# A change to a kernel

A Trainium2 kernel in raw Bass. Each change is traced through the code before it is run; then its result is given, and at the end why.

## The inputs

From the reference program:

~~~python
D_MODEL = 1024
BATCH = 1
SEQ = 256
DEPTH = 1
HEAD_DIM = 64
MOBA_HEADS = 8
DSA_HEADS = 8
N_HEADS = MOBA_HEADS + DSA_HEADS
MIX_WIDTH = N_HEADS * HEAD_DIM
MOBA_WIDTH = MOBA_HEADS * HEAD_DIM
DSA_WIDTH = DSA_HEADS * HEAD_DIM
MOBA_BLOCK = 256
MOBA_TOPK = 3
IDX_HEADS = 4
IDX_DIM = 64
DSA_TOPK_MAX = 256
N_BUCKETS = 32
MAX_DISTANCE = 4096
PEER_HEADS = 8
PEER_NKEYS = 128
PEER_EXPERTS = PEER_NKEYS * PEER_NKEYS
PEER_DKEY = 256
PEER_TOPK = 16
Q_CHUNK = 128
T_CHUNK = 128
EPS = 1e-6
PROJ_SIZES = (MOBA_WIDTH, MOBA_WIDTH, MOBA_WIDTH, DSA_WIDTH, DSA_WIDTH, DSA_WIDTH,
              IDX_HEADS * IDX_DIM, IDX_DIM, IDX_HEADS)
PROJ_WIDTH = 3 * MOBA_WIDTH + 3 * DSA_WIDTH + IDX_HEADS * IDX_DIM + IDX_DIM + IDX_HEADS
DEPTH_2 = 2
N_MIXERS = 2
ROPE_THETA = 10000.0
NORM_EPS = 1e-6
Q_BLOCK = 128
NSA_Q_HEADS = D_MODEL // HEAD_DIM
NSA_KV_HEADS = 4
NSA_GROUP = NSA_Q_HEADS // NSA_KV_HEADS
CMP_BLOCK = 32
CMP_STRIDE = 16
CMP_HIDDEN = 4 * HEAD_DIM
SEL_BLOCK = 64
def setup_inputs(seed=0):
    out = dict(first_inputs(seed))
    for name, value in second_inputs(seed + 1).items():
        if name != "x":
            out[name + "_2"] = value
    return out
def setup_inputs(seed=0):
    import zlib
    import numpy as np
    out = dict(_drawn_inputs(seed))
    spreads = {}
    factors = {'norm_attn': 7.068,
     'norm_ffn': 6.368,
     'norm_final': 7.559,
     'nsa_phi_b1_2': 44.17,
     'nsa_phi_b2_2': 41.144,
     'swa_sinks_2': 12.721,
     'ada_b_2': 3.611,
     'norm_g_2': 2.931,
     'nsa_cmp_pe_2': 4.271}
    for name, (base, spread) in spreads.items():
        noise = np.random.default_rng([zlib.crc32(name.encode()), seed]).standard_normal(out[name].shape)
        drawn = base * np.exp(spread * noise) if base else spread * noise
        out[name] = __import__('jax').numpy.asarray(drawn.astype(out[name].dtype))
    for name, factor in factors.items():
        out[name] = (out[name] * factor).astype(out[name].dtype)
    return out
~~~

## The kernel

This version passes the check below. Parts that the changes do not touch are left out, as marked.

~~~python
from contextlib import ExitStack
import numpy as np
import concourse.bass as bass
from concourse import mybir
F32 = mybir.dt.float32
F32R = mybir.dt.float32r
BF16 = mybir.dt.bfloat16
I32 = mybir.dt.int32
U32 = mybir.dt.uint32
ALU = mybir.AluOpType
ACT = mybir.ActivationFunctionType
AX = mybir.AxisListType.X
P = 128
D = 1024
DB = D // P
T = 256
# ... lines 17 to 30 left out
STREAM = [
# ... lines 32 to 35 left out
    ("nsa", 16),
# ... lines 37 to 39 left out
    ("swa", 10),
# ... lines 41 to 51 left out
NTH_SPLIT = {c: i for i, c in enumerate(SPLIT)}
# ... lines 53 to 56 left out
NTH_BY_DVE = {c: i for i, c in enumerate(BY_DVE)}
NTH_BY_POOL = {c: i for i, c in enumerate(BY_POOL)}
# ... lines 59 to 125 left out
START_AT = {piece: c for c, piece in enumerate(START_ORDER)}
# ... lines 127 to 175 left out
A_ACC2 = {v: i * D for i, v in enumerate([8, 9, 10, 6, 7, 11])}
# ... lines 177 to 180 left out
def two_blocks(nc, a):
    ctx = ExitStack()
    with ctx:
# ... lines 184 to 189 left out
        S = Sem()
# ... lines 191 to 206 left out
        HTL = at("ht_low", "ht", [P, DB, T], F32R)
        HTH = at("ht_high", "hth", [P, DB, T], F32R)
# ... lines 209 to 237 left out
        banks = ctx.enter_context(nc.psum_tensor("banks", [P, 8, 512], F32))
# ... lines 239 to 273 left out
        def y_wait(engine, n, t, hf):
            if t and hf:
                engine.wait_ge(S["chunk_used"], LAST_OF_Y[n] + 1)
# ... lines 277 to 325 left out
        HIDT = A(A_HIDT, T)
        window_rows = [slice(0, 60), slice(HD, HD + 60)]
        SQUARES = A(A_PT, D)
        WIKH, WIKL = narrow[:, 0], narrow[:, 1]
        NARROW_T = A(A_SCORE, T)
        WGH, WGL = narrow[:, 0, :, 0:48], narrow[:, 1, :, 0:48]
        RELU = A(A_RELU, 2, T)
        WG = A(A_WG, DB, 48)
        GATE = A(A_GATE, 2, 48)
        def rel(t, h):
            if t == 0:
                return banks[:, 5 - h % 2, (h % 2) * T + (h // 2) * P:(h % 2) * T + (h // 2 + 1) * P]
            return banks[:, 6 + h % 2, (h // 2) * T:(h // 2 + 1) * T]
        tile = [slice(0, P), slice(P, T)]
        half = [slice(0, HD), slice(HD, P)]
        def plan(kinds, unit0, step0, order=lambda s: 0):
            steps, unit = [], unit0
            for g in range(4):
                for t in range(TT):
                    ks = kinds(g)
                    for n, kind in enumerate(ks):
                        steps.append(dict(kind=kind, unit=unit, t=t, g=g, first=n == 0, last=n == len(ks) - 1))
                    unit += 1
            steps.sort(key=order)
            return [dict(s, n=step0 + i) for i, s in enumerate(steps)]
        att1 = plan(lambda g: ["moba" if g < 2 else "dsa"], 0, 0)
        att2 = plan(lambda g: ["sel", "win", "cmp"], 8, 8, lambda s: (s["g"], s["g"] == 0 and s["last"]))
        att3 = plan(lambda g: ["swa"], 16, 32)
        def width(s):
            return N_CMP if s["kind"] == "cmp" else P * (s["t"] + 1)
        chunk = FIRST_CHUNK
        OUTS = {}
        n_out = 0
        for name, n in [("qk1", 18), ("wq", 16), ("u", NKEYS), ("nsa", 16), ("up2", 32), ("swa", 10), ("up3", 32)]:
            OUTS[name] = n_out
            n_out += n
# ... lines 362 to 368 stand in the diff
            sp.dma_start(cvec[:], a["cvec"]).then_inc(S["c_loaded"], 16)
            sp.dma_start(X[:], a["x"].rearrange("a (t p) d -> p (a t) d", p=P)).then_inc(S["x_loaded"], 16)
            def load_chunk(c, more=0):
                s = c % SLOTS
                sp.wait_ge(S["chunk_used"], more + (c - SLOTS + 1))
                src = a["stream"][c] if isinstance(more, int) else a["stream"][bass.ds(more + c, 1)].rearrange("o p n -> (o p) n")
                sp.dma_start(ring[:, s, :], src).then_inc(S[f"slot{s}"], 16)
            def load_ada(i, slots, used, chunk_of_ada, landed, more=0):
                if used is not None:
                    sp.wait_ge(S["ada_used"], more + used)
                src = a["ada"][chunk_of_ada] if isinstance(more, int) else \
                    a["ada"][bass.ds(more + chunk_of_ada, 1)].rearrange("o p n -> (o p) n")
                sp.dma_start(A(slots[i % 2], D), src).then_inc(S[f"{landed}{i % 2}"], 16)
            for c in range(2 * DB):
                kind, k = START_ORDER[c]
                if c >= STARTS:
                    before, nth = START_ORDER[c - STARTS]
                    sp.wait_ge(S["row_pieces" if before == "row" else "ada_used"], nth + 1)
                sp.dma_start(A(ADA_START[c % STARTS], D), a["ada"][k if kind == "row" else DB + k]).then_inc(S[f"ada1_slot{c % STARTS}"], 16)
            for c in range(SLOTS):
                sp.dma_start(ring[:, c, :], a["stream"][c]).then_inc(S[f"slot{c}"], 16)
            def load_chunks(lo, hi):
                rounds = (hi - lo) // SLOTS
                if rounds:
                    with sp.Fori(0, rounds) as r:
                        for s in range(SLOTS):
                            load_chunk(lo + s, r * SLOTS)
                for c in range(lo + rounds * SLOTS, hi):
                    load_chunk(c)
            for k in range(DB):
                load_chunk(SLOTS + 2 * k)
                if k == 0:
                    sp.wait_ge(S["row_pieces"], 6)
                load_ada(k, ADA_QK1, ADA_BEFORE["qk1"] + k - 1 if k >= 2 else 6, 2 * DB + k, "ada_beside")
                load_chunk(SLOTS + 2 * k + 1)
            def load_ada_att1(k):
# ... lines 405 to 432 left out
            sp.wait_ge(S["chunk_used"], chunk["v"])
# ... lines 434 to 448 left out
            ahead = chunk["nsa"]
# ... lines 450 to 497 left out
        def _(pool):
# ... lines 499 to 518 left out
            low(chunk["nsa"] + 1)
            split_done(2)
            lows(chunk["nsa"] + 2, chunk["phi"])
            pool.memset(A(A_VCC, D + 4 * 2 * N_CMP), 0.0).then_inc(S["cmp_zeroed"], 1)
            lows(chunk["out2"] + HIGHS, chunk["mlp2"])
            lows(chunk["mlp2"] + 1, chunk["mlp2"] + 3)
            low(chunk["swa"] + 1)
            split_done(4)
            lows(chunk["swa"] + 2, chunk["mlp3"])
            lows(chunk["mlp3"] + 1, chunk["mlp3"] + 3)
        @block.tensor
        def _(pe):
            def arrived(c):
                pe.wait_ge(S[f"slot{c % SLOTS}"], 16 * (c // SLOTS + 1))
            def arrived_split(c, more=0):
                if c in NTH_BY_DVE:
                    pe.wait_ge(S["low_by_dve"], more + (NTH_BY_DVE[c] + 1))
                else:
                    pe.wait_ge(S["low_by_pool"], more + (NTH_BY_POOL[c] + 1))
                return WH[:, c % HIGHS, :], WL[:, c % SLOTS, :]
            def passes(out, w, x, start, stop, **kw):
                (wh, wl), (xh, xl) = w, x
                pe.matmul(out, wh, xh, start=start, stop=False, **kw)
                pe.matmul(out, wh, xl, start=False, stop=False, **kw)
                return pe.matmul(out, wl, xh, start=False, stop=stop, **kw)
            def columns_of(w, lo, n):
                return w[0][:, lo:lo + n], w[1][:, lo:lo + n]
            def chunk_blocks(c, out, rhs, more=0, middle=None):
                w = arrived_split(c, more)
                for k in range(DB):
                    if middle and k == DB // 2:
                        middle()
                    m = passes(out, columns_of(w, k * P, P), rhs(k), k == 0, k == DB - 1)
                m.then_inc(S["chunk_used"], 1)
            def out_bank(n, more=None):
                if more is None:
                    if n >= 2:
                        pe.wait_ge(S["out_taken"], n - 2 if n - 2 in PAIRED else n - 1)
                else:
                    pe.wait_ge(S["out_taken"], more + (n - 1))
# ... lines 559 to 573 stand in the diff
                first_pair(chunk[name], OUTS[name], norm)
                for m in range(2, n):
                    chunk_blocks(chunk[name] + m, out_bank(OUTS[name] + m), rhs)
                    for i in range(m + 1) if m == 2 else [m]:
                        between(i)
            def h_rhs(k):
                return HTH[:, k, :], HTL[:, k, :]
            def h_tile(k, t):
                return HTH[:, k, tile[t]], HTL[:, k, tile[t]]
            def norm_transpose(n, between=lambda: None):
                for t in range(TT):
                    if t:
                        between()
                    pe.wait_ge(S["xn_ready"], TT * n + t + 1)
                    for b in range(DB):
                        m = pe.matmul(xt(n, b)[:, tile[t]], (ZN if n == 2 else X)[:, t, b * P:(b + 1) * P], rdiag[:, t, :],
                                      start=True, stop=True)
                        if t == TT - 1 and b % 2:
                            m.then_inc(S["xt_ready"], 1)
            def y_ready(units, k):
                pe.wait_ge(S["y_low_ready"], units + 2 * (k // 2) + 2)
            def wait_high(n, k):
                if k in DVE_BLOCKS:
                    pe.wait_ge(S["hth_by_dve"], 2 * n + DVE_BLOCKS.index(k) + 1)
                else:
                    pe.wait_ge(S["hth_by_act"], 6 * n + ACT_BLOCKS.index(k) + 1)
            def keep_busy(n, bank):
                for _ in range(n):
                    pe.matmul(banks[:, bank, :], ident_b[:], const[:, 0:T].bitcast(BF16), start=True, stop=True)
            def ada_columns(accs, call):
                n = len(accs)
                for b in range(DB):
                    if b in (2, 5) and call in (5, 8, 9, 10):
                        keep_busy(2, 13 - SUM_BANK[call])
                    for v, acc in enumerate(accs):
                        at = b * n + v
                        m = pe.matmul(banks[:, SUM_BANK[call], at:at + 1], acc[:, b * P:(b + 1) * P], ones[:, 0:1],
                                      start=True, stop=True)
                m.then_inc(S["ada_summed"], 1)
            def ada_row_half(accs, bank, hf):
                n = len(accs)
                for v, acc in enumerate(accs):
# ... lines 616 to 629 left out
            def deep(name, chunks, cols, per=1, ready=None, y=None, rows_after=(), bank=0):
                lead = LEAD if y is not None else 0
                for c in range(chunks - lead):
# ... lines 633 to 641 left out
                    m.then_inc(S["chunk_used"], 1)
# ... lines 643 to 645 left out
                for t in range(TT if lead else 0):
                    for k in range(chunks - lead, chunks):
# ... lines 648 to 654 left out
                        if t:
                            m.then_inc(S["chunk_used"], 1)
# ... lines 657 to 664 left out
            def scores(s, keys, queries):
# ... lines 666 to 669 left out
                if kind == "swa":
# ... lines 671 to 675 left out
                outs = [banks[:, 2 * (n % 2) + j % 2, (j // 2) * T:(j // 2) * T + w] for j in range(4)]
                for pair in range(2 if kind == "cmp" else 0):
                    o = banks[:, 2 * (n % 2) + pair, :].rearrange("p (i c) -> p i c", i=2)[:, :, 0:w]
                    pe.matmul(o, Q2[:, 2 * g + pair, tile[t]], KCC[:, g, :, :], start=True, stop=False, skip_group_check=True)
                for j in range(0 if kind == "cmp" else 4):
                    h = 4 * g + j
                    hp = half[h % 2]
                    pe.matmul(outs[j], queries(s, h)[hp, tile[t]], keys(s, h)[hp, 0:w], start=j < 2, stop=False,
                              skip_group_check=True)
                for par in range(2):
# ... lines 686 to 689 left out
                    if kind in ("moba", "dsa"):
                        first = 4 * g + par
                        m = pe.matmul(o, flip, BIAS[:, first:first + 3:2, T - w:T], start=False, stop=kind == "moba",
                                      skip_group_check=True)
                    if kind == "dsa":
                        m = pe.matmul(o, ident_b[:], mask(sel_b[:, t, 0:w]), start=False, stop=True, skip_group_check=True)
                    if kind in ("sel", "win"):
                        m = pe.matmul(last, ident_b[:], mask(mask_b[:, 0, P:T]), start=False, stop=True, skip_group_check=True)
                    if kind == "swa":
                        m = pe.matmul(o, ident_b[:], mask(mask_b[:, 1, T - w:T]), start=False, stop=True, skip_group_check=True)
                    if kind == "cmp":
                        m = pe.matmul(o, ident_b[:], mask(cmp_b[:, t, 0:w]), start=False, stop=True, skip_group_check=True)
# ... lines 702 to 715 left out
            def values(s, vals, shared):
# ... lines 717 to 721 left out
                if s["kind"] == "cmp":
                    for pair in range(2):
                        m = pe.matmul(banks[:, 6 + u % 2, pair * P:(pair + 1) * P], VCC[:, g, pair, :], PT[:, n % 2, 0, 0, :],
                                      start=False, stop=s["last"], skip_group_check=True)
                elif shared:
                    for kt in range(kts):
                        for par in range(2):
                            m = pe.matmul(banks[half[par], 6 + u % 2, 0:T], vals(s, 4 * g, kt), PT[:, n % 2, par::2, kt, :],
                                          start=s["first"] and kt == 0, stop=s["last"] and kt == kts - 1, skip_group_check=True)
                else:
                    for jj in range(2):
                        for kt in range(kts):
                            for j in (2 * jj, 2 * jj + 1):
                                m = pe.matmul(banks[half[j % 2], 6 + u % 2, (j // 2) * P:(j // 2 + 1) * P],
                                              vals(s, 4 * g + j, kt), PT[:, n % 2, j, kt, :],
                                              start=s["first"] and j < 2 and kt == 0, stop=s["last"] and kt == kts - 1,
                                              skip_group_check=True)
                m.then_inc(S["values_done"], 1)
            def attention(steps, keys, queries, vals, beside={}, sums={}, shared=True):
# ... lines 741 to 744 left out
                for i, s in enumerate(steps):
# ... lines 746 to 781 left out
            out = out_bank(OUTS["qk1"])
            for i, k in enumerate(BLOCK_ORDER):
# ... lines 784 to 787 left out
            m.then_inc(S["chunk_used"], 1)
            chunk_blocks(chunk["qk1"] + 1, out_bank(OUTS["qk1"] + 1), h_rhs)
# ... lines 790 to 793 left out
            for m in range(2, 18):
                chunk_blocks(chunk["qk1"] + m, out_bank(OUTS["qk1"] + m), h_rhs)
# ... lines 796 to 800 left out
            pe.wait_ge(S["out_taken"], OUTS["qk1"] + 18)
# ... lines 802 to 831 left out
            pe.wait_ge(S["out_taken"], OUTS["wq"] + 16)
            for t in range(TT):
                for hp in range(16):
# ... lines 835 to 841 left out
                    if t == 1 and hp % 8 == 7:
                        m.then_inc(S["chunk_used"], 1)
                    elif hp % 4 == 3:
                        m.then_inc(S["sk_ready"], 1)
            u0, o0 = chunk["u"], OUTS["u"]
            with pe.Fori(0, WOVEN // SLOTS) as r:
                for s in range(SLOTS):
                    out = out_bank(o0 + s, r * SLOTS)
# ... lines 850 to 860 left out
            def woven(i, more=0):
                out = out_bank(o0 + WOVEN + i, more)
# ... lines 863 to 869 left out
            for j in range(WOVEN + GROUPS // 2, NKEYS):
                chunk_blocks(u0 + j, out_bank(o0 + j), h_rhs)
            v0 = chunk["v"]
            def expert(j, t, first, last, w):
                x = gated(j)
                for hf in range(2):
                    m = passes(y_part(t, hf), (x[:, 0, tile[t]], x[:, 1, tile[t]]), columns_of(w, hf * 512, 512), first, last,
                               skip_group_check=True)
# ... lines 878 to 880 left out
            def experts(j, first, more=0):
# ... lines 882 to 885 left out
                m.then_inc(S["chunk_used"], 1)
# ... lines 887 to 902 left out
            for t in range(TT):
                for j in range(NKEYS - LEAD, NKEYS):
# ... lines 905 to 907 left out
                    if t:
                        m.then_inc(S["chunk_used"], 1)
            def rope(units, u0, raw0, more):
                for i, (raw, kind, par) in enumerate(units):
                    u = u0 + i
                    pe.wait_ge(S["out_taken"], raw0 + raw + 1)
# ... lines 914 to 926 left out
            def roped_product(name, n, units, u0, norm, beside={}):
                by = {}
                for i, u in enumerate(units):
                    by.setdefault(u[0], []).append((i, u))
                def between(m):
                    for i, u in by.get(m - 1, []):
                        rope([u], u0 + i, OUTS[name], 0)
# ... lines 934 to 936 left out
                for m in (n - 1,):
                    for i, u in by.get(m, []):
                        rope([u], u0 + i, OUTS[name], 0)
            def mlp(name, norm):
                c0, o0, h0 = chunk["mlp" + name], OUTS["up" + name], 32 * (int(name) - 2)
                def up(c, n, more=None):
                    chunk_blocks(c, out_bank(n, more), h_rhs, more=0 if more is None else more * 2)
# ... lines 944 to 950 left out
                def down(c, j, first=False, more=0):
# ... lines 952 to 955 left out
                    m.then_inc(S["chunk_used"], 1)
                first_pair(c0, o0, norm)
                for j in range(4):
                    up(c0 + 2 + 2 * j, o0 + 2 + j)
                    down(c0 + 3 + 2 * j, j, first=j == 0)
                with pe.Fori(0, 6) as r:
                    for j in range(4, 8):
                        up(c0 + 2 + 2 * j, o0 + 2 + j, more=r * 4)
                        down(c0 + 3 + 2 * j, j, more=r * 4)
                for j in range(30, 32):
                    up(c0 + 28 + j, o0 + j)
                for t in range(TT):
                    for j in range(32 - LEAD, 32):
                        w = arrived_split(c0 + 32 + j)
                        pe.wait_ge(S["hidden_ready"], h0 + j + 1)
                        m = down_tile(w, j, t, False, j == 31)
                        if t:
                            m.then_inc(S["chunk_used"], 1)
# ... lines 974 to 982 left out
            roped_product("nsa", 16, ROPES2, 0, 2, beside={13: narrow_gates})
            def half_sum(hf):
                for b in range(4 * hf, 4 * hf + 4):
                    at = T + b
                    m = pe.matmul(banks[:, SUM_BANK[7], at:at + 1], A(A_ACC2[8], D)[:, b * P:(b + 1) * P], ones[:, 0:1], start=False, stop=True,
                                  skip_group_check=True)
# ... lines 989 to 994 left out
            pe.wait_ge(S["out_taken"], OUTS["nsa"] + 16)
            deep("nsa_v", 4, 512, per=2, bank=6)
            def phi_hidden():
# ... lines 998 to 1000 left out
                for q in range(4):
# ... lines 1002 to 1004 left out
                    for l in range(4):
                        for kv in range(2):
                            m = pe.matmul(banks[window_rows[kv], 7, 0:T], WIN[:, kv, 4 * q + l, :],
                                          ring[:, (c + kv) % SLOTS, l * T:(l + 1) * T], start=q == 0 and l == 0, stop=False,
                                          skip_group_check=True)
                            if l == 3:
                                m.then_inc(S["chunk_used"], 1)
                pe.wait_ge(S["ones_row_ready"], 1)
                for kv in range(2):
                    m = pe.matmul(banks[window_rows[kv], 7, 0:T], ones_row[0:1, 0:60], A(A_B1R, 2, T)[0:1, kv, :],
                                  start=False, stop=True, skip_group_check=True)
# ... lines 1016 to 1057 left out
            def turn_values():
                pe.wait_ge(S["out_taken"], OUTS["swa"] + 2)
# ... lines 1060 to 1062 left out
            roped_product("swa", 10, ROPES3, ROPE2, 4, beside={2: turn_values})
# ... lines 1064 to 1072 left out
        def _(act):
# ... lines 1074 to 1085 left out
                junk = XN[:, t, :] if n == 1 else SQUARES
                part, at = 72 + 2 * (n % 2) + t, 2 * n + t
                for hf in range(2):
                    act.wait_ge(S["x_ready"], x_group([0, 3, 4, 5][HALVED.index(n)], t, hf))
                    to = at if hf else part
                    act.activation(junk[:, cols[hf]], X[:, t, cols[hf]], ACT.Square, accum_out=small[:, to:to + 1])\
                        .then_inc(S["act_sums"], 1)
                act.wait_ge(S["act_sums"], SQUARED[n] + 2 * t + 2)
                act.wait_ge(S["x_bias"], 2 * HALVED.index(n) + t + 1)
                act.activation(small[:, 16 + at:17 + at], small[:, at:at + 1], ACT.Sqrt,
                               scale=1.0 / D, bias=small[:, part + 4:part + 5]).then_inc(S["rms_ready"], 1)
            def y_squares(k, t):
                at = 2 * (k % 2) + t
                part, rest, bias, rms = (small[:, i + at:i + at + 1] for i in (48, 64, 68, 52))
                y_wait(act, 2 + k, t, 0)
                act.activation(SQUARES[:, cols[0]], y_part(t, 0), ACT.Square, accum_out=part).then_inc(S["y_sums"], 1)
                act.wait_ge(S["y_sums"], 4 * k + 2 * t + 1)
                act.activation(bias, part, ACT.Identity, scale=1.0 / D, bias=epsc[:]).then_inc(S["y_bias"], 1)
                y_wait(act, 2 + k, t, 1)
                act.activation(SQUARES[:, cols[1]], y_part(t, 1), ACT.Square, accum_out=rest).then_inc(S["y_sums"], 1)
                act.wait_ge(S["y_sums"], 4 * k + 2 * t + 2)
                act.wait_ge(S["y_bias"], 2 * k + t + 1)
                act.activation(rms, rest, ACT.Sqrt, scale=1.0 / D, bias=bias).then_inc(S["y_rms"], 1)
            def take_ada(n, call):
                act.wait_ge(S["ada_rows_ready"], ROW_CALLS.index(call) + 1)
                bank = SUM_BANK[call] - 1
                act.activation(A(ADA_ROWS[call], D)[0:n, :], banks[0:n, bank:bank + 2, :].rearrange("p a b -> p (a b)"), ACT.Copy)\
                    .then_inc(S["ada_rows_taken"], 1)
            def load_roots():
                act.activation(small[:, 62:63], epsc[:], ACT.Sqrt)
            def high(c, more=None):
                slot, n = f"slot{c % SLOTS}", 16 * (c // SLOTS + 1)
                act.wait_ge(S[slot], n if more is None else more * 16 + n)
                act.activation(WH[:, c % HIGHS, :], ring[:, c % SLOTS, :], ACT.Copy).then_inc(S["high_ready"], 1)
            def used(c, more=None, between=lambda: None):
                act.wait_ge(S["chunk_used"], c + 1 if more is None else more * SLOTS + (c + 1))
# ... lines 1122 to 1127 stand in the diff
                v = 6 * layer + (SH2 if kind else SH1)
                def take_high(i):
                    b = ACT_BLOCKS[i]
                    act.wait_ge(S["ht_by_act"], 6 * n + i + 1)
                    act.activation(HTH[:, b, :], HT[:, b, :], ACT.Copy).then_inc(S["hth_by_act"], 1)
                for i, b in enumerate(ACT_BLOCKS):
                    act.wait_ge(S["xt_ready"], DB // 2 * n + b // 2 + 1)
                    act.activation(HT[:, b, :], xt(n, b), ACT.Identity,
                                   scale=scl[:, n, b:b + 1], bias=mod[:, v, b:b + 1]).then_inc(S["ht_by_act"], 1)
                    if i:
                        take_high(i - 1)
                take_high(5)
# ... lines 1140 to 1145 stand in the diff
                n, w = s["n"], width(s)
                act.wait_ge(S["negmax_ready"], n + 1)
                if n >= 2:
                    act.wait_ge(S["probs_transposed"], n - 1)
                for j in range(4):
                    bank, col = (j // 2, j % 2) if s["kind"] == "cmp" else (j % 2, j // 2)
                    dst = PACKED[:, n % 2, 32 * j:32 * j + w] if s["kind"] == "cmp" else PR[:, n % 2, j, 0:w]
                    m = act.activation(dst, banks[:, 2 * (n % 2) + bank, col * T:col * T + w],
                                       ACT.Exp, bias=negmax[:, n % 2, j:j + 1], accum_out=sums[:, n % 2, j:j + 1])
                if s["kind"] == "swa":
                    act.wait_ge(S["sink_shifted"], n + 1 - att3[0]["n"])
                    act.activation(dsink[:, n % 2, :], dsink[:, n % 2, :], ACT.Exp).then_inc(S["exp_done"], 1)
                else:
                    m.then_inc(S["exp_done"], 1)
            def take_probs(s):
                n, w = s["n"], width(s)
                act.wait_ge(S["probs_transposed"], n + 1)
                if n >= 2:
                    act.wait_ge(S["values_done"], n - 1)
                kts = -(-w // P)
                if s["kind"] == "cmp":
                    act.activation(PT[:, n % 2, 0, 0, :], banks[:, 4, 0:P], ACT.Copy).then_inc(S["pt_taken"], 1)
                else:
                    act.activation(PT[:, n % 2, :, 0:kts, :],
                                   banks[:, 4:6, :].rearrange("p b (j k c) -> p (b j) k c", j=2, k=2)[:, :, 0:kts, :],
                                   ACT.Copy).then_inc(S["pt_taken"], 1)
            def take_values(s):
                n, u = s["n"], s["unit"]
                act.wait_ge(S["values_done"], n + 1)
                act.activation(HTH[:, 2 * s["g"]:2 * s["g"] + 2, tile[s["t"]]],
                               banks[:, 6 + u % 2, 0:T].rearrange("p (j c) -> p j c", j=2), ACT.Copy)\
                    .then_inc(S["y_high_ready"], 1)
            def attention(steps, first=lambda i: None, beside=lambda i: None):
                exps(steps[0])
                for i, s in enumerate(steps):
                    first(i)
# ... lines 1182 to 1216 left out
            act.wait_ge(S["chunk_used"], 1)
# ... lines 1218 to 1234 left out
            outs = banks[:, 4:6, :].rearrange("p a b -> p (a b)")[:, T:T + 4 * P]
            act.activation(outs, outs, ACT.Relu).then_inc(S["index_taken"], 1)
            act.wait_ge(S["index_ready"], 2)
            outs = banks[:, 6:8, :].rearrange("p a b -> p (a b)")
            act.activation(outs, outs, ACT.Relu).then_inc(S["index_taken"], 1)
# ... lines 1240 to 1268 left out
            for t in range(TT):
                for q in range(4):
                    if t and q % 2:
                        act.wait_ge(S["chunk_used"], chunk["subkeys"] + q // 2 + 1)
# ... lines 1273 to 1276 left out
            def experts(first, last):
                c0, o0 = chunk["u"], OUTS["u"]
                def take_gelu(c, o, dst, r):
                    used(c, r)
                    act.activation(dst, banks[:, 6 + o % 2, 0:T], ACT.Gelu).then_inc(S["out_taken"], 1)
                for j in range(first * SLOTS, (first + 1) * SLOTS):
                    take_gelu(c0 + j, o0 + j, GA[:, j, :], None)
                if last == first + 1:
                    return
                with act.Fori(first + 1, last) as r:
                    for s in range(SLOTS):
                        take_gelu(c0 + s, o0 + s, GA[:, bass.ds(r * SLOTS + s, 1), :].rearrange("p o t -> p (o t)"), r)
# ... lines 1289 to 1310 left out
            def woven(i, r=None):
# ... lines 1312 to 1314 left out
                def take_gelu():
                    out = banks[:, 6 + (OUTS["u"] + WOVEN + i) % 2, 0:T]
# ... lines 1317 to 1335 left out
                gated_high(j)
            act.wait_ge(S["out_taken"], OUTS["u"] + NKEYS)
            with act.Fori(0, NKEYS // SLOTS - 1) as r:
                for s in range(SLOTS):
                    used(chunk["v"] + s, r, lambda: gated_high(s + 2, r * SLOTS))
            ahead = {NKEYS - 8: [NKEYS - 6], NKEYS - 7: [NKEYS - 5, NKEYS - 4], NKEYS - 6: [NKEYS - 3, NKEYS - 2],
                     NKEYS - 5: [NKEYS - 1]}
            take_ada(1, 4)
            for j in range(NKEYS - SLOTS, NKEYS - LEAD):
                used(chunk["v"] + j, None, lambda: [gated_high(i) for i in ahead[j]])
                if j in (NKEYS - 8, NKEYS - 7):
                    f = j - (NKEYS - 8)
                    act.wait_ge(S["phase_ready"], f + 1)
                    act.activation([SIN, COS][f], [SIN, COS][f], ACT.Sin).then_inc(S["tables_ready"], 1)
                if j == NKEYS - 6:
                    load_roots()
                if j == NKEYS - 5:
                    take_gate(1)
            used(chunk["v"] + NKEYS - 4)
            square_sum(2, 0)
            square_sum(3, 0)
            used(chunk["v"] + NKEYS - 3)
            used(chunk["v"] + NKEYS - 2)
            square_sum(2, 1)
            square_sum(3, 1)
            scaled(2)
            used(chunk["v"] + NKEYS - 1)
            last_unit = {}
            for i, (raw, kind, par) in enumerate(ROPES2):
                last_unit[raw] = i
            for m in range(16):
                used(chunk["nsa"] + m)
                o = OUTS["nsa"] + m
                if m in (2, 3):
                    dst, scale = VC[:, m - 2, :], 1.0
                else:
# ... lines 1372 to 1377 stand in the diff
                    act.activation(TURN[0:48, :], banks[0:48, 4, 0:T], ACT.Copy).then_inc(S["gate_turning"], 1)
                if m == 5:
                    act.wait_ge(S["rope_done"], 2)
                    for kv, src in ((0, KC), (1, VC)):
                        if kv:
                            act.wait_ge(S["out_taken"], OUTS["nsa"] + 4)
                        for par in range(2):
                            for shift in range(2):
                                act.dma_start(Z[half[shift], kv, par::2, 0:T - 1], src[half[par], :, shift:shift + T - 1])\
                                    .then_inc(S[f"z_loaded{kv}"], 16)
            act.wait_ge(S["gate_ready"], 1)
            act.activation(GATE, banks[:, 5, 0:T].rearrange("p (t c) -> p t c", t=2)[:, :, 0:48], ACT.Exp, scale=-1.0)\
                .then_inc(S["gate_taken"], 1)
            for c in range(4):
                used(chunk["nsa_v"] + c)
            for t in range(TT):
                act.activation(VV[:, t, :], banks[:, 6 + t, :], ACT.Copy).then_inc(S["vv_taken"], 1)
            def take_hidden(i):
                if i == 1:
                    act.wait_ge(S["phi_done"], 1)
                    for r in window_rows:
                        act.activation(HIDT[r, :], banks[r, 7, 0:T], ACT.Gelu_apprx_tanh).then_inc(S["hid_ready"], 1)
            def beside_att2(i):
                if i == 2:
                    act.wait_ge(S["cmp_ready"], 1)
                    act.wait_ge(S["cmp_zeroed"], 1)
                    for par in range(2):
                        act.activation(KCC[half[par], :, par, :], banks[half[par], 7, 0:60].rearrange("p (g c) -> p g c", g=4),
                                       ACT.Identity, bias=A(A_B2K, 1)[half[par], :]).then_inc(S["cmp_taken"], 1)
                    for j in range(4):
                        rows = slice(32 * j, 32 * j + N_CMP)
                        act.activation(VCC[rows, :, j // 2, (j % 2) * HD:(j % 2 + 1) * HD],
                                       banks[rows, 7, T:2 * T].rearrange("p (g c) -> p g c", g=4), ACT.Copy).then_inc(S["cmp_taken"], 1)
                if i >= len(att2) - HIGHS:
                    used(chunk["phi"] + 8 + i - len(att2))
            attention(att2, take_hidden, beside_att2)
            def hidden(name):
                c0, o0, base = chunk["mlp" + name], OUTS["up" + name], 32 * (int(name) - 2)
                def relu(j, more=None):
                    if more is not None:
# ... lines 1418 to 1423 stand in the diff
                    used(c0 + j, None, lambda: relu(j))
                for j in range(4):
                    used(c0 + 2 + 2 * j, None, lambda: relu(j + 2))
                    used(c0 + 3 + 2 * j)
                with act.Fori(1, 7) as r:
                    for j in range(4):
                        used(c0 + 2 + 2 * j, r, lambda: relu(j + 2, r))
                        used(c0 + 3 + 2 * j, r)
                for j in range(30, 32):
                    used(c0 + 28 + j, None, lambda: relu(j))
            def branch_end(k, first):
                y_squares(k, 0)
                used(first)
                x_squares(4 + k, 0)
                used(first + 1)
                y_squares(k, 1)
                used(first + 2)
                x_squares(4 + k, 1)
                scaled(3 + k)
                used(first + 3)
            used_deep("out2", (2, 2), (3, 3))
            branch_end(0, chunk["out2"] + 4)
            hidden("2")
            branch_end(1, chunk["mlp2"] + 60)
            last_unit = {}
            for i, (raw, kind, par) in enumerate(ROPES3):
                last_unit[raw] = ROPE2 + i
            for m in range(10):
                used(chunk["swa"] + m)
# ... lines 1453 to 1458 stand in the diff
                    act.wait_ge(S["values_turned"], 1)
                    act.activation(VV[:, :, 0:P], banks[:, 4, 0:T].rearrange("p (t c) -> p t c", t=2), ACT.Copy)\
                        .then_inc(S["vv_taken"], 1)
            attention(att3)
            act.wait_ge(S["branch_gate_ready"], 4)
            used_deep("out3", (4, 2), (5, 3))
            branch_end(2, chunk["out3"] + 4)
            hidden("3")
            for t in range(TT):
                y_squares(3, t)
        @block.vector
        def _(dve):
            links = [0]
            def link(ins):
                links[0] += 1
                ins.then_inc(S["dve_link"], 1)
                dve.wait_ge(S["dve_link"], links[0])
            def add_ada(k, w, acc, layer):
                x = csilu[:, layer, k:k + 1]
                if k:
                    m = dve.scalar_tensor_tensor(out=acc, in0=w, scalar=x, in1=acc, op0=ALU.mult, op1=ALU.add)
                else:
                    m = dve.tensor_scalar(acc, w, x, None, ALU.mult)
                m.then_inc(S["ada_used"], 1)
            def mod_columns(vs, call):
                n = len(vs)
                vecs = slice(vs[0], vs[-1] + 1, vs[1] - vs[0] if n > 1 else 1)
                dve.wait_ge(S["ada_summed"], call + 1)
                dve.tensor_tensor(mod[:, vecs, :], banks[:, SUM_BANK[call], 0:n * DB].rearrange("p (b v) -> p v b", v=n),
                                  ada_b[:, vecs, :], ALU.add).then_inc(S["mod_ready"], 1)
                dve.wait_ge(S["mod_ready"], call + 1)
            def ada_piece(i, used, landed, slots, acc, layer, more=0, landed_more=0):
                dve.wait_ge(S[f"{landed}{i % 2}"], landed_more + 16 * (i // 2 + 1))
                dve.wait_ge(S["ada_used"], more + used)
                add_ada(i % DB, A(slots[i % 2], D), acc, layer)
            def branch_gate(n):
                layer, kind = divmod(n, 2)
# ... lines 1496 to 1521 left out
            def shift_banks(n):
# ... lines 1523 to 1529 left out
                def high(b):
                    i = 2 * n + DVE_BLOCKS.index(b) + 1
                    dve.wait_ge(S["ht_by_dve"], i)
                    dve.tensor_copy(HTH[:, b, :], HT[:, b, :]).then_inc(S["hth_by_dve"], 1)
                def rest(b):
# ... lines 1535 to 1538 left out
                    dve.tensor_tensor(HTL[:, b, :], HT[:, b, :], HTH[:, b, :], ALU.subtract).then_inc(S["ht_low"], 1)
# ... lines 1540 to 1548 left out
            def split_narrow(w, wh, wl):
                link(dve.tensor_copy(wh, w))
                dve.tensor_tensor(wl, w, wh, ALU.subtract).then_inc(S["narrow_split"], 1)
            def maxima(s):
# ... lines 1553 to 1556 left out
                if s["kind"] != "swa":
# ... lines 1558 to 1565 left out
            def scale_probs(s):
# ... lines 1567 to 1569 left out
                if kind == "swa":
# ... lines 1571 to 1582 left out
            def y_low(s):
                dve.wait_ge(S["y_high_ready"], s["unit"] + 1)
                y = slice(2 * s["g"], 2 * s["g"] + 2), tile[s["t"]]
                dve.tensor_tensor(HTL[:, y[0], y[1]], banks[:, 6 + s["unit"] % 2, 0:T].rearrange("p (j c) -> p j c", j=2),
                                  HTH[:, y[0], y[1]], ALU.subtract).then_inc(S["y_low_ready"], 1)
            def attention(steps, beside=lambda i: None):
                maxima(steps[0])
                for i, s in enumerate(steps):
# ... lines 1591 to 1722 left out
            for t in range(TT):
# ... lines 1724 to 1738 left out
                for i, (op, k) in enumerate([(ALU.logical_shift_right, 4), (ALU.bitwise_and, 15)]):
# ... lines 1740 to 1773 left out
            def apply_gelu(i, more=0):
                dve.wait_ge(S["gelu_ready"], more + (i + 1))
                g = GA[:, WOVEN + i, :] if isinstance(more, int) else GA[:, bass.ds(more + (WOVEN + i), 1), :].rearrange("p o t -> p (o t)")
                o = OUTS["u"] + WOVEN + i
                dve.tensor_tensor(g, banks[:, 6 + o % 2, 0:T], g, ALU.mult).then_inc(S["out_taken"], 1)
            def woven(i, more=0):
                dve.wait_ge(S["out_taken"], more + (OUTS["u"] + WOVEN + i))
# ... lines 1781 to 1803 left out
            for i in range(GROUPS // 2, NKEYS - WOVEN):
                dve.wait_ge(S["out_taken"], OUTS["u"] + WOVEN + i)
# ... lines 1806 to 1832 left out
            def phases():
# ... lines 1834 to 1838 left out
                for f, r in enumerate([SIN, COS]):
# ... lines 1840 to 1866 left out
            for t in range(TT):
# ... lines 1868 to 1873 left out
                if t == 0:
                    low(chunk["nsa"])
# ... lines 1876 to 1879 left out
            def rope(units, u0, dst, only=None):
                for i, (raw, kind, par) in enumerate(units):
# ... lines 1882 to 1960 left out
            def hidden(name):
                c0, o0, base = chunk["mlp" + name], OUTS["up" + name], 32 * (int(name) - 2)
# ... lines 1963 to 1965 left out
                def one(j, more=0):
                    s = j % 2
                    dve.wait_ge(S["out_taken"], more + (o0 + j + 1))
# ... lines 1969 to 1975 left out
                for j in range(2):
                    one(j)
                    low(c0 + j + 4)
                    ada(j)
                for j in range(2, 4):
                    one(j)
                    low(c0 + 2 * j + 2)
                    low(c0 + 2 * j + 3)
                    ada(j)
                with dve.Fori(0, 3) as r:
                    for j in range(4, 12):
                        one(j, r * 8)
                        low(c0 + 2 * j + 2, r * 16)
                        low(c0 + 2 * j + 3, r * 16)
                        ada(j, r)
                for j in (28, 29):
                    one(j)
                    low(c0 + 2 * j + 2)
                    low(c0 + 2 * j + 3)
                for j in (30, 31):
                    one(j)
                    low(c0 + 32 + j)
# ... lines 1998 to 2013 left out
            branch_end(1, chunk["swa"])
# ... lines 2015 to 2083 left out
~~~

## The check

Each version is built for the chip and then run in the instruction-level simulator with its race detector on. The run must end, and the outputs must be finite and agree with the reference within bounds. A version can fail by a data race, a semaphore race, a deadlock, NaN or inf, wrong values, a read of memory that it has not written, or a refusal by the build. The simulator fills memory that was never written with NaN and refuses most reads of bytes that still belong to an earlier tile.

## Change 1, to the kernel above

~~~diff
--- before.py
+++ after.py
@@ -362,7 +362,9 @@
         ROPE2, ROPE3 = len(ROPES2), len(ROPES3)
         PAIRED = [OUTS[name] for name in ("wq", "nsa", "up2", "swa", "up3")]
         def out_home(n):
-            return banks[:, 2 if n in PAIRED else 6 + n % 2, 0:T]
+            if n - 1 in PAIRED:
+                return banks[:, 7, T:2 * T]
+            return banks[:, 7 if n in PAIRED else 6 + n % 2, 0:T]
         block = ctx.enter_context(nc.Block())
         @block.sync
         def _(sp):
@@ -559,15 +561,16 @@
                 return out_home(n)
             def first_pair(c, o, norm):
                 ws = [arrived_split(c + i) for i in range(2)]
-                outs = [out_bank(o + i) for i in range(2)]
+                pe.wait_ge(S["out_taken"], o)
+                outs = [out_home(o + i) for i in range(2)]
                 for i, k in enumerate(BLOCK_ORDER):
                     wait_high(norm, k)
-                    for (wh, wl), out in zip(ws, outs):
-                        pe.matmul(out, wh[:, k * P:(k + 1) * P], HTH[:, k, :], start=i == 0, stop=False)
-                        pe.matmul(out, wl[:, k * P:(k + 1) * P], HTH[:, k, :], start=False, stop=False)
+                    for n, (wh, wl) in enumerate(ws):
+                        pe.matmul(outs[n], wh[:, k * P:(k + 1) * P], HTH[:, k, :], start=i == 0 and n == 0, stop=False, skip_group_check=True)
+                        pe.matmul(outs[n], wl[:, k * P:(k + 1) * P], HTH[:, k, :], start=False, stop=False, skip_group_check=True)
                     pe.wait_ge(S["ht_low"], DB * norm + i + 1)
-                    for (wh, wl), out in zip(ws, outs):
-                        m = pe.matmul(out, wh[:, k * P:(k + 1) * P], HTL[:, k, :], start=False, stop=i == DB - 1)
+                    for n, (wh, wl) in enumerate(ws):
+                        m = pe.matmul(outs[n], wh[:, k * P:(k + 1) * P], HTL[:, k, :], start=False, stop=i == DB - 1, skip_group_check=True)
                         if i == DB - 1:
                             m.then_inc(S["chunk_used"], 1)
             def product(name, n, rhs, norm, between=lambda m: None):
@@ -1122,6 +1125,9 @@
                 between()
                 if c + HIGHS in NTH_SPLIT:
                     high(c + HIGHS, more)
+            def pair_done(o, c):
+                if o in PAIRED:
+                    act.wait_ge(S["chunk_used"], c + 2)
             def scaled(n):
                 layer, kind = divmod(n, 2)
                 act.wait_ge(S["scl_ready"], n + 1)
@@ -1140,6 +1146,7 @@
             def take(name, n, dst, func=ACT.Copy, scale=lambda m: 1.0, between=lambda m: None):
                 for m in range(n):
                     used(chunk[name] + m)
+                    pair_done(OUTS[name] + m, chunk[name])
                     act.activation(dst(m), out_home(OUTS[name] + m), func, scale=scale(m)).then_inc(S["out_taken"], 1)
                     between(m)
             def exps(s):
@@ -1372,6 +1379,7 @@
                     dst, scale = RAW[:, m % 3, :], 0.125 if 4 <= m < 12 else 1.0
                     if m >= 3 and m - 3 in last_unit:
                         act.wait_ge(S["rope_done"], last_unit[m - 3] + 1)
+                pair_done(o, chunk["nsa"])
                 act.activation(dst, out_home(o), ACT.Copy, scale=scale).then_inc(S["out_taken"], 1)
                 if m == 14:
                     act.wait_ge(S["gate_products"], 1)
@@ -1418,6 +1426,8 @@
                         act.wait_ge(S["hidden_ready"], more * 4 + (base + j - 1))
                     elif j >= 2:
                         act.wait_ge(S["hidden_ready"], base + j - 1)
+                    if j == 0:
+                        pair_done(o0, c0)
                     act.activation(RELU[:, j % 2, :], out_home(o0 + j) if j < 2 else banks[:, 6 + (o0 + j) % 2, 0:T], ACT.Relu)\
                         .then_inc(S["out_taken"], 1)
                 for j in range(2):
@@ -1453,6 +1463,7 @@
                 o = OUTS["swa"] + m
                 if m >= 3 and m - 3 in last_unit:
                     act.wait_ge(S["rope_done"], last_unit[m - 3] + 1)
+                pair_done(o, chunk["swa"])
                 act.activation(TURN if m == 1 else RAW[:, m % 3, :], out_home(o), ACT.Copy, scale=0.125 if m > 1 else 1.0)\
                     .then_inc(S["out_taken"], 1)
                 if m == 3:
~~~

### Trace

1. The hunks in order.
- `out_home`: first output o of a pair moves from bank 2 to `banks[:, 7, 0:T]`. Second output o+1 moves from bank 6+(o+1)%2, columns 0:T, to `banks[:, 7, T:2 * T]`.
- `first_pair`: the two `out_bank` waits give way to `pe.wait_ge(S["out_taken"], o)`. `start` is set only on the first matmul of output 0, and `skip_group_check=True` is added.
- New `pair_done(o, c)`: ScalarE waits for `chunk_used >= c + 2` when o is in PAIRED.
- `take`, the nsa loop, `relu` at j == 0 and the swa loop each call it before reading `out_home`.

2. Numbers. OUTS is qk1 0, wq 18, u 34, nsa 34+NKEYS, up2 50+NKEYS, swa 82+NKEYS, up3 92+NKEYS. The definition of NKEYS is left out; the reference has 128 keys, giving PAIRED = [18, 162, 178, 210, 220]. All are even for any even NKEYS. So before the change o+1 lay in bank 7, columns 0:256, and o+2 lies in bank 6, o+3 in bank 7, columns 0:256.

3. Shapes. T:2T is columns 256:512 of a 512-column fp32 bank, within one bank. No space is added, and both outputs remain TensorE writes and ScalarE reads of PSUM, which are legal.

4. Do the two groups accumulate correctly in one bank? The Trainium skill, "PSUM — Partial Sum Buffer", states that a first matmul clears the written-bits of the whole bank on the quadrants it writes, and that a second group in disjoint columns may then begin without the flag and overwrite. At i=0, n=0 the first matmul clears bank 7 on all 128 partitions and writes 0:256; the next adds. At i=0, n=1 `start=False` finds the bits of 256:512 clear and overwrites; its `wl` partner adds. From i=1 to i=7 everything adds. No other `start=True` matmul is issued inside `first_pair`, so both sums are right.

5. Are the writes into bank 7 ordered after earlier `out_taken` readers? Old waits: `out_bank(o)` gave `out_taken >= o-1` (o-2 is not paired), `out_bank(o+1)` gave `>= o`. The new wait is the stronger of the two. With o=18 it means outputs 0 to 17 have been taken, output 17 being the last in bank 7. The old code already wrote `banks[:, 7, 0:T]` under that wait, so the left half is covered as before.

6. Who last read `banks[:, 7, T:2T]`, the newly written half? The old first matmul in bank 7 came at the same point in TensorE's stream, but at columns 0:256 only, so each pair is taken in turn.
- wq: the index Relu touches banks 6:8 whole before attention 1, and TensorE later consumed attention results; the waits are left out.
- up2: `VV` reads bank 7 whole and `VCC` reads `banks[rows, 7, T:2 * T]` on ScalarE during attention 2. Before the pair TensorE waits in `wait_high(norm, k)` and on `xn_ready`, which follow ScalarE work issued after completion waits such as `act_sums`. TensorE's values matmuls also consume VV and VCC.
- `ada_columns` sums and `keep_busy(2, 13 - SUM_BANK[call])`: since 13-6=7 and 13-7=6, SUM_BANK is 6 or 7 for those calls. `mod_columns` reads columns `0:n * DB`, in the left half.
- `half_sum` writes column `T + b` of `SUM_BANK[7]` after `roped_product("nsa", ...)`. Its reader and SUM_BANK are left out, as are `xt` and `y_part`.
A same-bank reader running beside the old write would have been a bank conflict in the old code too, because the guard is by bank and not by address. So the right half opens no new window at the start of a pair.

7. Does `half_sum` depend on written-bits that the change alters? It uses `start=False` at columns 256 to 263. If its bank is 7, the pair sets bits there. Output 165 (o+3) goes through `chunk_blocks` with `start` at k == 0 in bank 7 and clears the whole bank, as do 167 to 177. They write only 0:256. `half_sum` runs after them, so the bits that the pair sets do not reach it and it behaves as before. Stale data in 256:512 differs but is replaced.

8. Does ScalarE read output o while TensorE still writes o+1 in the same bank? At i == 7 two increments occur: n=0 brings `chunk_used` to c+1, n=1 to c+2. `used(c)` waits for c+1 only, so the read of o needs more. `pair_done` supplies c+2 at all five sites: `take` for wq, the nsa loop at m=0, `relu(0)` for "2" and "3", the swa loop at m=0. For m>0 `o in PAIRED` is false. Output o+1 is read after `used(c+1)`, also c+2. Both increments sit on matmuls, and the value c+2 was already waited on.

9. Can `pair_done` deadlock? The last matmul of the pair needs both weight splits (waited at the top), `wait_high` and `ht_low`. All were satisfied before c+1, and the n=1 matmul follows the n=0 matmul with no wait between. In `relu(0)` the wait precedes `high(c0 + HIGHS)`, which the pair does not need. The wait always resolves.

10. What follows the pair on TensorE? `out_bank(o+2)` has n-2 in PAIRED and waits for `out_taken >= o`, already met. Output 20 writes bank 6 while ScalarE reads bank 7: different banks. `out_bank(o+3)`, n=21: 19 is not paired, so it waits for `>= 20`, meaning outputs 18 and 19 are both taken. Only then is bank 7 cleared and rewritten. Output 22 waits for 21 and reuses bank 6. In `mlp`, `up(c0+2, o0+2)` and `up(c0+4, o0+3)` take the same waits through `out_bank(n, None)`. The `down` target between them is left out; it is not bank 7 unless it clashed with the old o+1 home too. `between(0..2)` ropes wait on `out_taken` and read SBUF copies.

11. Do all readers follow the move? `take`, the nsa loop, the swa loop and `relu` for j<2 call `out_home`. `relu` for j>=2 uses 6+(o0+j)%2, which agrees with `out_home` there, since only o0 and o0+1 are remapped. The `u` outputs 34 to 161 are unaffected: neither n nor n-1 is paired. `first_pair` is called only through `product` and `mlp`; qk1 uses `out_bank` directly. ScalarE's two reads of bank 7 come from one engine, and VectorE's `one(j)` waits on `out_taken` before lines that are left out.

12. Weighing. The accumulation idiom holds, reuse of bank 7 is guarded by `out_taken`, and no wait can stall. The remaining doubt lies in unprinted users of bank 7's right half. The riskiest new access is ScalarE's read of `banks[:, 7, 0:T]` beside TensorE's last write to 256:512, closed by `act.wait_ge(S["chunk_used"], c + 2)`. The version should pass.

Verdict before the run: it passes the check (chance of passing: 85 in 100).

### Result

The version passed the check. It also gave the right result on a Trainium2 chip.

## Why change 1 passed

A near version failed with a data race:

~~~text
PsumBankConflict: PSUM bank conflict (core 0): Activation READ(banks) and the earlier PE WRITE(banks) both use PSUM bank 7, partitions 0-31, and nothing orders them: the earlier instruction is PE instruction #961 and engine Activation is only synchronized with PE instructions through #960.
Prior Instruction I-2596 :  PE Matmult out=[dt.float32@banks_set+3840:[[4096, 128], [1, 256]]] in=[dt.float32r@ht_low_57_set+1792:[[2048, 128], [1, 256]], dt.float32r@weights_high_55_set+3968:[[4096, 128], [1, 128]]] start_tensor_calc=False stop_tensor_calc=True tile_size=(128, 128) tile_position=(0, 0)  update:S[chunk_used]++1
[cut]
~~~

From that version to this one:

~~~diff
--- before.py
+++ after.py
@@ -1126,4 +1126,7 @@
                 if c + HIGHS in NTH_SPLIT:
                     high(c + HIGHS, more)
+            def pair_done(o, c):
+                if o in PAIRED:
+                    act.wait_ge(S["chunk_used"], c + 2)
             def scaled(n):
                 layer, kind = divmod(n, 2)
@@ -1144,4 +1147,5 @@
                 for m in range(n):
                     used(chunk[name] + m)
+                    pair_done(OUTS[name] + m, chunk[name])
                     act.activation(dst(m), out_home(OUTS[name] + m), func, scale=scale(m)).then_inc(S["out_taken"], 1)
                     between(m)
@@ -1376,4 +1380,5 @@
                     if m >= 3 and m - 3 in last_unit:
                         act.wait_ge(S["rope_done"], last_unit[m - 3] + 1)
+                pair_done(o, chunk["nsa"])
                 act.activation(dst, out_home(o), ACT.Copy, scale=scale).then_inc(S["out_taken"], 1)
                 if m == 14:
@@ -1422,4 +1427,6 @@
                     elif j >= 2:
                         act.wait_ge(S["hidden_ready"], base + j - 1)
+                    if j == 0:
+                        pair_done(o0, c0)
                     act.activation(RELU[:, j % 2, :], out_home(o0 + j) if j < 2 else banks[:, 6 + (o0 + j) % 2, 0:T], ACT.Relu)\
                         .then_inc(S["out_taken"], 1)
@@ -1457,4 +1464,5 @@
                 if m >= 3 and m - 3 in last_unit:
                     act.wait_ge(S["rope_done"], last_unit[m - 3] + 1)
+                pair_done(o, chunk["swa"])
                 act.activation(TURN if m == 1 else RAW[:, m % 3, :], out_home(o), ACT.Copy, scale=0.125 if m > 1 else 1.0)\
                     .then_inc(S["out_taken"], 1)
~~~

Both outputs of a pair now live in bank 7, at `0:T` and `T:2 * T`. The weak place is ScalarE's read of the first output. At `i == DB - 1` two consecutive matmuls increment `chunk_used`: n=0 makes it c+1, n=1 makes it c+2. `used(c)` waits for c+1 only. The rule comes from the Trainium skill, "PSUM — Partial Sum Buffer": two engines in one bank and quadrant collide even at disjoint columns. `act.wait_ge(S["chunk_used"], c + 2)` in `pair_done` holds the read until the pair's last write has completed.

The near version lacks that wait. Its message names I-2596, a matmul with `stop_tensor_calc=True` and `chunk_used++1`. It writes `banks_set+3840` = 7×512+256, which is `banks[:, 7, T:2 * T]`. Its input `ht_low` at +1792 = 7×256 is block 7. Its weights at +3968 = 3×1024+7×128 would be the fourth high slot if slots are 1024 wide, which is not printed. Activation is synchronized through #960 and the writer is #961, matching the n=0 and n=1 matmuls. The reader's instruction is cut. It is likely the wq copy in `take`. Message and skill page agree. Before the change the first output sat in bank 2, so c+1 sufficed.

The flag `start=i == 0 and n == 0` keeps the second group from clearing the first group's bits. No run of a variant with two starts is shown.

The trace in hindsight. The forecast was right, for the right cause. Step 8 decided it: c+1 against c+2, closed at four call sites serving five pairs.

Step 7 is false in "as do 167 to 177": nsa covers outputs 162 to 177, so the bank 7 outputs after 165 are only the odd ones, 167, 169, …, 177; the even ones use bank 6. Step 9 stands: `used` calls `between()` before `high(c + HIGHS, more)`, so in `relu(0)` the wait does precede that call, and the pair's last matmul follows the n=0 matmul with no wait between them.

Steps 2, 6, 7 and 10 rested on left-out lines: NKEYS, `SUM_BANK`, `xt`, `y_part`, the `down` target. The simulator pass and the chip run settle those doubts for these inputs.

To carry over. When a change packs two matmul outputs into one PSUM bank and quadrant, and TensorE does not wait for the read of the first before it writes the second, check that the reader of the first waits until the last matmul into that bank has completed, not just the last into its own columns. Where the two groups are open at once, check also that only the first matmul issued there carries `start`.
